# A change to a kernel

A Trainium2 kernel in Tile. Each change is traced through the code before it is run; then its result is given, and at the end why.

## The inputs

From the reference program:

~~~python
D_MODEL = 2048
BATCH = 1
SEQ = 256
DEPTH = 1
DEC_BATCH = 8
DEC_SEQ = 8
PAST_LEN = 1024
PAGE_SIZE = 128
D_CONV = D_MODEL // 2
CONV_WIDTH = 3
HEAD_DIM = 64
N_HEADS = (D_MODEL // 2) // HEAD_DIM
N_KV_HEADS = N_HEADS // 4
GROUP = N_HEADS // N_KV_HEADS
D_ATTN = N_HEADS * HEAD_DIM
D_KV = N_KV_HEADS * HEAD_DIM
WINDOW = 128
NUM_BUCKETS = 32
MAX_DISTANCE = 128
D_FF = -(-8 * D_MODEL // (3 * 256)) * 256
EPS = 1e-6
SPLIT_SIZES = (D_CONV, D_CONV, D_CONV, D_ATTN, D_KV, D_KV, D_MODEL, D_MODEL)
D_IN_PROJ = 3 * D_CONV + D_ATTN + 2 * D_KV + 2 * D_MODEL
kernel_name = 'hybrid_shortconv_swa_sink_decoder_step'
_drawn_inputs = setup_inputs
def setup_inputs(seed: int = 0) -> dict:
    key = jax.random.key(seed)
    ks = jax.random.split(key, 20)
    f32 = jnp.float32
    wc = min(WINDOW, PAST_LEN)
    def nrm(k, shape, scale):
        return jax.random.normal(k, shape, f32) * scale
    return {
        'x_prompt': nrm(ks[0], (BATCH, SEQ, D_MODEL), 1.0),
        'x_sample': nrm(ks[1], (DEC_BATCH, DEC_SEQ, D_MODEL), 1.0),
        'cache_k': nrm(ks[2], (DEPTH, DEC_BATCH, wc, N_KV_HEADS, HEAD_DIM), 1.0),
        'cache_v': nrm(ks[3], (DEPTH, DEC_BATCH, wc, N_KV_HEADS, HEAD_DIM), 1.0),
        'state_conv': nrm(ks[4], (DEPTH, DEC_BATCH, CONV_WIDTH - 1, D_CONV), 1.0),
        'rel_bias': nrm(ks[5], (NUM_BUCKETS, N_HEADS), 0.5),
        'w_in': nrm(ks[6], (DEPTH, D_MODEL, D_IN_PROJ), D_MODEL ** -0.5),
        'w_conv': nrm(ks[7], (DEPTH, CONV_WIDTH, D_CONV), CONV_WIDTH ** -0.5),
        'w_conv_out': nrm(ks[8], (DEPTH, D_CONV, D_MODEL), D_CONV ** -0.5),
        'sinks': nrm(ks[9], (DEPTH, N_HEADS), 0.5),
        'w_attn_out': nrm(ks[10], (DEPTH, D_ATTN, D_MODEL), D_ATTN ** -0.5),
        'w_o': nrm(ks[11], (DEPTH, D_MODEL, D_MODEL), D_MODEL ** -0.5),
        'g_mix': 1.0 + nrm(ks[12], (DEPTH, D_MODEL), 0.02),
        'g_ffn': 1.0 + nrm(ks[13], (DEPTH, D_MODEL), 0.02),
        'w_gate': nrm(ks[14], (DEPTH, D_MODEL, D_FF), D_MODEL ** -0.5),
        'w_up': nrm(ks[15], (DEPTH, D_MODEL, D_FF), D_MODEL ** -0.5),
        'w_down': nrm(ks[16], (DEPTH, D_FF, D_MODEL), D_FF ** -0.5),
        'g_final': 1.0 + nrm(ks[17], (D_MODEL,), 0.02),
    }
def setup_inputs(seed=0):
    import zlib
    import numpy as np
    out = dict(_drawn_inputs(seed))
    spreads = {}
    factors = {'sinks': 8.0, 'g_ffn': 4.149, 'g_final': 2.825}
    for name, (base, spread) in spreads.items():
        noise = np.random.default_rng([zlib.crc32(name.encode()), seed]).standard_normal(out[name].shape)
        drawn = base * np.exp(spread * noise) if base else spread * noise
        out[name] = __import__('jax').numpy.asarray(drawn.astype(out[name].dtype))
    for name, factor in factors.items():
        out[name] = (out[name] * factor).astype(out[name].dtype)
    return out
~~~

## The kernel

This version passes the check below. Parts that the changes do not touch are left out, as marked.

~~~python
import math
from contextlib import ExitStack
import concourse.bass as bass
import concourse.tile as tile
from concourse import mybir
from concourse._compat import with_exitstack
F32 = mybir.dt.float32
F32R = mybir.dt.float32r
AF = mybir.ActivationFunctionType
ALU = mybir.AluOpType
AX = mybir.AxisListType
PSUM = bass.MemoryType.PSUM
D = 2048
TP, NB, TS = 256, 8, 8
T = TP + NB * TS
DC = 1024
NH, NKV, HD, GRP = 16, 4, 64, 4
DKV = NKV * HD
WIN = 128
NBK = 32
FF = 5632
EPS = 1e-6
NEG = -1.0e30
P = 128
KC = D // P
CW = 256
KT = 4
O_B, O_C, O_H, O_Q = 0, DC, 2 * DC, 3 * DC
O_K = O_Q + NH * HD
O_V = O_K + DKV
O_GC = O_V + DKV
O_GA = O_GC + D
EL = 384
TOK = [(0, 128), (128, 128), (256, 64)]
@with_exitstack
def hybrid_layer(ctx: ExitStack, tc: tile.TileContext, a: dict, o: list):
    nc = tc.nc
    y_p, y_s, nk_p, nv_p, ncv_p, nk_s, nv_s, ncv_s = o
    w_in = a["w_in"][0]
    w_co = a["w_conv_out"][0]
    w_ao = a["w_attn_out"][0]
    w_o = a["w_o"][0]
    w_g = a["w_gate"][0]
    w_u = a["w_up"][0]
    w_d = a["w_down"][0]
    cst = ctx.enter_context(tc.tile_pool(name="cst", bufs=1))
    wp = ctx.enter_context(tc.tile_pool(name="wp", bufs=3))
    wk = ctx.enter_context(tc.tile_pool(name="wk", bufs=2))
    acc = ctx.enter_context(tc.tile_pool(name="acc", bufs=4, space=PSUM))
    aux = ctx.enter_context(tc.tile_pool(name="aux", bufs=4, space=PSUM))
    dr = ctx.enter_context(tc.tile_pool(name="dr", bufs=1, space=bass.MemoryType.DRAM))
    def ps_acc(name):
        return acc.tile([P, 512], F32, tag="acc", name=name)
    def ps_aux(name):
        return aux.tile([P, 512], F32, tag="aux", name=name)
    uid = [0]
    def u(s):
        uid[0] += 1
        return f"{s}_{uid[0]}"
    def after(*marks):
        es = ExitStack()
        for m in marks:
            es.enter_context(tc.issue_after(m.ins))
        return es
    UL = TP + 2 + NB * (TS + 2)
    def tmp(tag, name):
        return wk.tile([P, UL], F32, tag=tag, name=u(name))
    def raw_tile():
        return wp.tile([P, KT, CW], F32, tag="wraw", name=u("wraw"), bufs=4)
    def part_tiles():
        hi = wp.tile([P, KT, CW], F32R, tag="whi", name=u("whi"), bufs=3)
        lo = wp.tile([P, KT, CW], F32R, tag="wlo", name=u("wlo"), bufs=3)
        return hi, lo
    def split_to(hi, lo, src):
        last["hi"] = nc.scalar.activation(hi, src, AF.Copy)
        last["lo"] = nc.vector.tensor_sub(lo, src, hi.bitcast(F32))
    def load_cols(w, k0, n, c0, behind=()):
        raw = raw_tile()
        nc.sync.dma_start(
            raw[:, :n, :],
            w[k0 * P:(k0 + n) * P, c0:c0 + CW].rearrange("(k p) n -> p k n", p=P),
        )
        hi, lo = part_tiles()
        with after(*behind):
            split_to(hi[:, :n, :], lo[:, :n, :], raw[:, :n, :])
        return hi, lo
    side_work = [None]
    pending = []
    last = {}
    def tick():
        if side_work[0] is not None:
            with after(*last.values()):
                next(side_work[0], None)
    def product(load, nk, xh, xl, name, tiles=None, loaded=None, before=None):
        ps = [ps_acc(u(name)) for _ in range(2)]
        k0 = 0
        for n in tiles or [min(KT, nk - k) for k in range(0, nk, KT)]:
            hi, lo = load(k0, n)
            if loaded:
                loaded()
            order = [(k, c) for k in range(n) for c in range(2)]
            if k0 + n == nk:
                order.sort(key=lambda kc: kc[1])
            for k, c in order:
                kc = k0 + k
                if before and c == 0:
                    before(kc)
                for i, (w, x) in enumerate(((hi, xh), (hi, xl), (lo, xh))):
                    last["mm"] = nc.tensor.matmul(
                        ps[c][:, :T], w[:, k, c * P:(c + 1) * P], x(kc),
                        start=(kc == 0 and i == 0), stop=(kc == nk - 1 and i == 2),
                    )
            k0 += n
            while pending:
                with after(last["lo"]):
                    pending.pop(0)()
            tick()
        return ps
    def flip(ap):
        *rest, (step, n) = ap.ap
        return bass.AP(ap.tensor, ap.offset + (n - 1) * step, [*rest, (-step, n)])
    ident = cst.tile([P, P], F32, name="ident")
    nc.gpsimd.memset(ident, 0.0)
    ident_in = nc.gpsimd.affine_select(
        out=ident, in_=ident, compare_op=ALU.not_equal, fill=1.0, base=0, pattern=[[-1, P]],
        channel_multiplier=1,
    )
    ones = cst.tile([P, P], F32, name="ones")
    nc.vector.memset(ones, 1.0)
    busy = cst.tile([P, 512], mybir.dt.bfloat16, name="busy")
    nc.vector.memset(busy, 1.0)
    vecs = cst.tile([P, 56], F32, name="vecs")
# ... lines 133 to 135 left out
    st_sb = cst.tile([P, 8, 2 * NB], F32, name="st_sb")
    sink_bc = cst.tile([P, NH], F32, name="sink_bc")
    nsink = cst.tile([P, NH], F32, name="nsink")
    sink_s = cst.tile([P, 1], F32, name="sink_s")
    bias_s = cst.tile([P, WIN + TS], F32, name="bias_s")
    blk = cst.tile([64, NB], F32, name="blk")
    rb = cst.tile([P, T], F32, name="rb")
    rbsq = cst.tile([P, T], F32, name="rbsq")
    rbq = cst.tile([P, T], F32, name="rbq")
    def rstd_of(ss, shape, name, pool, out=None):
        v = pool.tile(shape, F32, tag=f"rs_v{shape[1]}", name=u(name))
        nc.vector.tensor_scalar(v, ss, 1.0 / D, EPS, op0=ALU.mult, op1=ALU.add)
        return inv_root(v, shape, name, pool, out)
    def inv_root(v, shape, name, pool, out=None):
        s = pool.tile(shape, F32, tag=f"rs_s{shape[1]}", name=u(name))
        r = pool.tile(shape, F32, tag=f"rs_r{shape[1]}", name=u(name))
        nc.scalar.activation(s, v, AF.Sqrt)
        nc.vector.reciprocal(r, s)
        nc.vector.scalar_tensor_tensor(s, r, -0.5, r, op0=ALU.mult, op1=ALU.mult)
        nc.vector.tensor_mul(s, s, v)
        out = r if out is None else out
        nc.vector.scalar_tensor_tensor(out, s, 1.5, r, op0=ALU.add, op1=ALU.mult)
        return out
    xp = ctx.enter_context(tc.tile_pool(name="xp", bufs=1))
    xh_t = xp.tile([P, KC, T], F32R, tag="xh", name="xh_t")
    xl_t = xp.tile([P, KC, T], F32R, tag="xl", name="xl_t")
    hT = xp.tile([P, KC, T], F32, name="hT")
    e_scr = dr.tile([NH, EL], F32, name="e_scr")
    def xh(kc):
        return xh_t[:, kc, :]
    def xl(kc):
        return xl_t[:, kc, :]
    def in_pair(c0, name, **kw):
        return product(lambda k0, n: load_cols(w_in, k0, n, c0), KC, xh, xl, name, **kw)
    zp = ExitStack()
    zz = zp.enter_context(tc.tile_pool(name="zz", bufs=1, side="right"))
    qs = zz.tile([P, 2, NB, GRP * TS], F32, name="qs")
    kT = zz.tile([P, 2, T], F32, name="kT")
    vT = zz.tile([P, 2, T], F32, name="vT")
    vn = [zz.tile([P, DKV], F32, name=f"vn{t}") for t in range(3)]
    sp = ExitStack()
    st = sp.enter_context(tc.tile_pool(name="st", bufs=1))
    vrow = st.tile([56, P], F32, name="vrow")
    xs = [st.tile([P, D], F32, name=f"x{t}") for t in range(3)]
    nc.vector.memset(xs[2][64:, :], 0.0)
    XB = [2, 2, 4, 4, 4]
    def x_load(i):
        cs = slice(sum(XB[:i]) * P, sum(XB[:i + 1]) * P)
        for t, (t0, tn) in enumerate(TOK):
            src = a["x_prompt"][0, t0:t0 + tn, :] if t < 2 else a["x_sample"].flatten_outer_dims()
            eng = nc.scalar if i == 0 and t == 1 else nc.sync
            eng.dma_start(xs[t][:tn, cs], src[:, cs])
# ... lines 188 to 190 left out
    for _ in range(9):
# ... lines 192 to 196 left out
    def x_prep(kc):
        pt = ps_aux(u("pt"))
        for t in range(3):
            nc.tensor.transpose(pt[:, t * P:(t + 1) * P], xs[t][:, kc * P:(kc + 1) * P], ident)
        m1 = nc.scalar.activation(xh_t[:, kc, :], pt[:, :T], AF.Copy, scale=g_mix[:, kc:kc + 1])
        m2 = nc.vector.scalar_tensor_tensor(
            xl_t[:, kc, :], pt[:, :T], g_mix[:, kc:kc + 1], xh_t[:, kc, :].bitcast(F32),
            op0=ALU.mult, op1=ALU.subtract,
        )
        mark[kc] = (m1, m2)
        nc.vector.tensor_copy(hT[:, kc, :], pt[:, :T])
    CK = 2 * DKV
    def load_kv(k0, n):
        raw = wp.tile([P, KT // 2, CK], F32, tag="wraw", name=u("wraw"), bufs=4)
        nc.sync.dma_start(
            raw[:, :n, :], w_in[k0 * P:(k0 + n) * P, O_K:O_K + CK].rearrange("(k p) n -> p k n", p=P)
        )
        hi = wp.tile([P, KT // 2, CK], F32R, tag="whi", name=u("whi"), bufs=3)
        lo = wp.tile([P, KT // 2, CK], F32R, tag="wlo", name=u("wlo"), bufs=3)
        with after(*((vecs_in,) if k0 == 0 else mark[k0])):
            split_to(hi[:, :n, :], lo[:, :n, :], raw[:, :n, :])
        return hi, lo
    def kv_product(tiles, x_after):
        ps = [ps_acc(u("kv")) for _ in range(4)]
        k0 = 0
# ... lines 222 to 234 left out
                    last["mm"] = nc.tensor.matmul(
                        ps[c][:, :T], w[:, k, c * P:(c + 1) * P], x(kc),
                        start=(kc == 0 and m == 0), stop=(kc == KC - 1 and m == 2),
                    )
# ... lines 239 to 241 left out
    srow = st.tile([2 * NB, DC], F32, name="srow")
    rel = st.tile([NBK, NH], F32, name="rel")
    oh = st.tile([NBK, WIN], F32, name="oh")
# ... lines 245 to 254 left out
    ss = st.tile([P, 3, 4], F32, name="ss")
    nc.vector.memset(ss, 0.5)
    def squares(h):
        for t, (t0, tn) in enumerate(TOK):
            junk = wk.tile([P, 512], F32, tag="junk", name=u("junk"), bufs=1)
            nc.scalar.activation(
                junk[:tn, :], xs[t][:tn, h * 512:(h + 1) * 512], AF.Square, accum_out=ss[:tn, t, h:h + 1]
            )
    def start_rest():
# ... lines 264 to 275 left out
        e_sb = st.tile([NH, EL], F32, name="e_sb")
# ... lines 277 to 292 left out
        s3 = st.tile([P, 3], F32, name="s3")
        nc.vector.tensor_reduce(s3, ss, axis=AX.X, op=ALU.add)
# ... lines 295 to 297 left out
        for t, (t0, tn) in enumerate(TOK):
            dg = st.tile([P, P], F32, name=f"dg{t}")
# ... lines 300 to 304 left out
    side_work[0] = start_rest()
    ps_kv = kv_product([1, 1] + [2] * 7, {0: (1,), 1: (2,), 3: (3,), 4: (4,)})
    for _ in side_work[0]:
# ... lines 308 to 314 left out
    yy = yp.enter_context(tc.tile_pool(name="yy", bufs=1))
    cv_h = yy.tile([P, 8, T], F32R, name="cv_h")
    cv_l = yy.tile([P, 8, T], F32R, name="cv_l")
    at_h = yy.tile([P, 8, T], F32R, name="at_h")
    at_l = yy.tile([P, 8, T], F32R, name="at_l")
    g18 = yy.tile([P, 8, 2 + 2 * NB], F32, name="g18")
    pr_p = ExitStack()
    pr = pr_p.enter_context(tc.tile_pool(name="pr", bufs=1, side="right"))
    q_sb = pr.tile([P, 8, TP], F32, name="q_sb")
    def kv_natural(t):
        t0, tn = TOK[t]
# ... lines 326 to 332 left out
        if t > 0:
            kn = zz.tile([P, DKV], F32, tag="kn", name=u("kn"), bufs=2)
# ... lines 335 to 343 left out
    def cache_shift():
        for dst, s in ((nk_s, a["cache_k"]), (nv_s, a["cache_v"])):
            with after(mark["q"]):
                nc.sync.dma_start(
                    dst[0, :, 0:WIN - TS].rearrange("b t h d -> b (t h d)"),
                    s[0, :, TS:WIN].rearrange("b t h d -> b (t h d)"),
                )
    PARTS = ((0, 0, WIN), (1, WIN, 3 * WIN))
    def bias_load(kv, gp):
        bias = pr.tile([P, 2, 2 * WIN], F32, tag="bias", name=u("bias"), bufs=2)
        nc.gpsimd.dma_start(
            bias,
            bass.AP(
                e_scr.tensor, e_scr.offset + (kv * GRP + gp * 2) * EL, [[1, P], [EL, 2], [1, 2 * WIN]]
            ),
        )
        return bias
    def prompt_scores(kv, gp, bias):
        j, par = kv // 2, kv % 2
        rows = slice(par * 64, par * 64 + 64)
        s = pr.tile([P, 2, 3 * WIN], F32, tag="s", name=u("s"), bufs=3)
# ... lines 365 to 381 left out
    def prompt_softmax(kv, gp, s):
        h0 = kv * GRP + gp * 2
        mx = wk.tile([P, 2, 2], F32, tag="mx", name=u("mx"))
        den = wk.tile([P, 2, 2], F32, tag="den", name=u("den"))
        es = wk.tile([P, 2, 2], F32, tag="es", name=u("es"))
        for i, k0, k1 in PARTS:
# ... lines 388 to 393 left out
        for i, k0, k1 in PARTS:
# ... lines 395 to 401 left out
    def prompt_norm(s, den, es):
        nc.vector.tensor_add(den, den, es)
        nc.vector.reciprocal(den, den)
        for i, k0, k1 in PARTS:
            for gi in range(2):
                nc.vector.tensor_scalar(
                    s[:, gi, k0:k1], s[:, gi, k0:k1], den[:, i, gi:gi + 1], None, op0=ALU.mult
                )
    def prompt_pt(s):
        pt = pr.tile([P, 3, 2 * WIN], F32, tag="pT", name=u("pT"), bufs=3)
        pa, pb = ps_aux(u("pp")), ps_aux(u("pp"))
        for gi in range(2):
            for kb in range(3):
                o0 = (kb % 2) * 256 + gi * WIN
                nc.tensor.transpose(
                    (pa if kb < 2 else pb)[:, o0:o0 + WIN], s[:, gi, kb * WIN:(kb + 1) * WIN], ident
                )
        nc.scalar.activation(pt[:, 0:2, :], pa.rearrange("p (b q) -> p b q", b=2), AF.Copy)
        nc.vector.tensor_copy(pt[:, 2, :], pb[:, 0:256])
        return pt
# ... lines 422 to 431 left out
        src = po.rearrange("p (b g q) -> p g b q", b=2, g=2)
# ... lines 433 to 438 left out
        units = [(j * 2 + par, gp) for j in range(2) for gp in range(2) for par in range(2)]
# ... lines 440 to 460 left out
    def sample_attention(sm):
        def keys(b):
            ck = sm.tile([P, DKV], F32, tag="ckv", name=u("ck"), bufs=4)
            nc.gpsimd.dma_start(ck, a["cache_k"][0, b].rearrange("t h d -> t (h d)"))
            return ck
        def keys_t(b, ck):
            kf = sm.tile([P, 2, W2], F32, tag="kf", name=u("kf"), bufs=3)
            pk = ps_aux(u("pck"))
            for j in range(2):
                nc.tensor.transpose(pk[:, j * P:(j + 1) * P], ck[:, j * P:(j + 1) * P], ident)
            nc.scalar.activation(kf[:, :, 0:WIN], pk[:, 0:256].rearrange("p (j k) -> p j k", j=2), AF.Copy)
            nc.scalar.activation(kf[:, :, WIN:W2], kT[:, :, TP + b * TS:TP + (b + 1) * TS], AF.Copy)
            return kf
        s = sm.tile([P, NB, W2], F32, name="s_s")
        cks = {b: keys(b) for b in range(2)}
        yield
        ps, base, kfs = None, 0, {}
# ... lines 478 to 502 left out
        def vals(b):
            cv = sm.tile([P, DKV], F32, tag="ckv", name=u("cv"), bufs=4)
            nc.gpsimd.dma_start(cv, a["cache_v"][0, b].rearrange("t h d -> t (h d)"))
            return cv
        cvs = {b: vals(b) for b in range(4)}
        mx = wk.tile([P, NB], F32, tag="smx", name="smx")
        den = wk.tile([P, NB], F32, tag="sden", name="sden")
        es = wk.tile([P, NB], F32, tag="ses", name="ses")
        nc.vector.tensor_reduce(mx, s, axis=AX.X, op=ALU.max)
# ... lines 512 to 524 left out
        pn = sm.tile([P, NB, TS], F32, name="pnew")
        nc.vector.tensor_copy(pn, s[:, :, WIN:W2])
        yield
        ptw = sm.tile([P, NB * P], F32, name="ptw")
# ... lines 529 to 535 left out
        pns = sm.tile([64, P], F32, name="pns")
        nc.vector.tensor_copy(pns, pp[:64, 0:P])
        ptn = sm.tile([64, NB, P], F32, name="ptn")
# ... lines 539 to 574 left out
    def kv_work():
        for t in range(3):
            kv_natural(t)
            yield
        cache_shift()
        yield
    def attention():
        yield from prompt_attention()
        pr_p.close()
        with tc.tile_pool(name="sm", bufs=1, side="right") as sm:
            yield from sample_attention(sm)
    def load_q(j, gp):
        def load(k0, n):
            raw = raw_tile()
            for two in range(2):
                c0 = O_Q + j * 512 + two * 256 + gp * P
                mark["q"] = nc.sync.dma_start(
                    raw[:, :n, two * P:(two + 1) * P],
                    w_in[k0 * P:(k0 + n) * P, c0:c0 + P].rearrange("(k p) n -> p k n", p=P),
                )
            hi, lo = part_tiles()
            for g in range(2):
                src = raw[:, :n, :].rearrange("p k (two g d) -> p k two g d", two=2, g=2)[:, :, :, g]
                dst = [
                    w[:, :n, g * P:(g + 1) * P].rearrange("p k (two d) -> p k two d", two=2) for w in (hi, lo)
                ]
                split_to(dst[0], dst[1], src)
            return hi, lo
        return load
    def q_out(j, gp, ps):
        for c in range(2):
            g = gp * 2 + c
            nc.vector.tensor_mul(q_sb[:, j * 4 + g, :], ps[c][:, :TP], rbq[:, :TP])
            nc.vector.tensor_mul(
                qs[:, j, :, g * TS:(g + 1) * TS], ps[c][:, TP:T].rearrange("p (b t) -> p b t", b=NB),
                rbq[:, TP:T].rearrange("p (b t) -> p b t", b=NB),
            )
    side_work[0] = kv_work()
# ... lines 613 to 616 left out
    side_work[0] = attention()
    for cp in range(4):
        c_sb = []
        ps = in_pair(O_C + cp * CW, "C")
        for c in range(2):
            t = tmp("ta", "csb")
            nc.vector.tensor_mul(t[:, :T], ps[c][:, :T], rbsq)
            c_sb.append(t)
        ps = in_pair(O_H + cp * CW, "H")
        conv = []
        for c in range(2):
            ch = cp * 2 + c
            ue = tmp("tb", "ue")
            us = ue[:, TP + 2:UL].rearrange("p (b t) -> p b t", b=NB)
            nc.gpsimd.memset(ue[:, 0:2], 0.0)
            nc.gpsimd.tensor_copy(us[:, :, 0:2], st_sb[:, ch, :].rearrange("p (b j) -> p b j", b=NB))
            nc.vector.tensor_mul(ue[:, 2:TP + 2], ps[c][:, :TP], c_sb[c][:, :TP])
            nc.vector.tensor_mul(
                us[:, :, 2:], ps[c][:, TP:T].rearrange("p (b t) -> p b t", b=NB),
                c_sb[c][:, TP:T].rearrange("p (b t) -> p b t", b=NB),
            )
            nc.gpsimd.tensor_copy(g18[:, ch, 0:2], ue[:, TP:TP + 2])
            nc.gpsimd.tensor_copy(g18[:, ch, 2:].rearrange("p (b j) -> p b j", b=NB), us[:, :, TS:])
            cv = tmp("tc", "cv")
            n = UL - 2
            nc.scalar.activation(cv[:, :n], ue[:, 0:n], AF.Copy, scale=wcv[:, ch:ch + 1])
            for jj in (1, 2):
                nc.vector.scalar_tensor_tensor(
                    cv[:, :n], ue[:, jj:jj + n], wcv[:, jj * 8 + ch:jj * 8 + ch + 1], cv[:, :n],
                    op0=ALU.mult, op1=ALU.add,
                )
            cs = cv[:, TP + 2:UL].rearrange("p (b t) -> p b t", b=NB)[:, :, 0:TS]
            nc.gpsimd.tensor_tensor(cv[:, :TP], cv[:, :TP], rb[:, :TP], op=ALU.mult)
            nc.gpsimd.tensor_tensor(cs, cs, rb[:, TP:T].rearrange("p (b t) -> p b t", b=NB), op=ALU.mult)
            conv.append((cv, cs))
        ps = in_pair(O_B + cp * CW, "B")
        for c in range(2):
            ch = cp * 2 + c
            cv, cs = conv[c]
            t = tmp("td", "bc")
            nc.vector.tensor_mul(t[:, :TP], ps[c][:, :TP], cv[:, :TP])
            nc.vector.tensor_mul(
                t[:, TP:T].rearrange("p (b t) -> p b t", b=NB),
                ps[c][:, TP:T].rearrange("p (b t) -> p b t", b=NB), cs,
            )
            split_to(cv_h[:, ch, :], cv_l[:, ch, :], t[:, :T])
    left = sum(1 for _ in side_work[0])
    assert left == 0, left
    side_work[0] = None
    zp.close()
    mp_ = ExitStack()
    mm = mp_.enter_context(tc.tile_pool(name="mm", bufs=1, side="right"))
    m_h = mm.tile([P, KC, T], F32R, name="m_h")
    m_l = mm.tile([P, KC, T], F32R, name="m_l")
    n18 = mm.tile([2 + 2 * NB, DC], F32, name="n18")
    def conv_state():
        for h in range(2):
            pg = ps_aux(u("pg"))
            for i in range(4):
                nc.tensor.transpose(pg[:18, i * P:(i + 1) * P], g18[:, h * 4 + i, :], ident)
            nc.vector.tensor_copy(n18[:, h * 512:(h + 1) * 512], pg[:18, :])
            yield
        nc.gpsimd.dma_start(ncv_p[0, 0], n18[0:2, :])
        nc.gpsimd.dma_start(ncv_s[0].rearrange("b j d -> (b j) d"), n18[2:18, :])
        yield
    side_work[0] = conv_state()
    def load_ao(c0):
        def load(k0, n):
            j = k0 // KT
            raw = raw_tile()
            for par in range(2):
                r0 = (2 * j + par) * GRP * HD
                nc.sync.dma_start(
                    raw[par * 64:(par + 1) * 64, :, :],
                    w_ao[r0:r0 + GRP * HD, c0:c0 + CW].rearrange("(g d) n -> d g n", d=HD),
                )
            hi, lo = part_tiles()
            split_to(hi, lo, raw)
            return hi, lo
        return load
    for mp in range(8):
        c0 = mp * CW
        sg = {}
        for nm, off, tag in (("gc", O_GC, "ta"), ("ga", O_GA, "tb")):
            ps = in_pair(off + c0, nm)
            for c in range(2):
                t = tmp(tag, nm)[:, :T]
                nc.vector.tensor_mul(t, ps[c][:, :T], rb)
                nc.scalar.activation(t, t, AF.Sigmoid)
                sg[nm, c] = t
        ps = product(
            lambda k0, n: load_cols(w_co, k0, n, c0), 8,
            lambda k: cv_h[:, k, :], lambda k: cv_l[:, k, :], "yc",
        )
        for c in range(2):
            nc.vector.tensor_mul(sg["gc", c], ps[c][:, :T], sg["gc", c])
        ps = product(
            load_ao(c0), 8, lambda k: at_h[:, k, :], lambda k: at_l[:, k, :], "ya",
        )
        for c in range(2):
            t = sg["ga", c]
            nc.vector.tensor_mul(t, ps[c][:, :T], t)
            nc.vector.tensor_add(t, t, sg["gc", c])
            split_to(m_h[:, mp * 2 + c, :], m_l[:, mp * 2 + c, :], t)
    yp.close()
    hp = ctx.enter_context(tc.tile_pool(name="hp", bufs=1))
    hacc = hp.tile([P, T], F32, name="hacc")
    rb2 = hp.tile([P, T], F32, name="rb2")
    hh_t = xp.tile([P, KC, T], F32R, tag="xh", name="hh_t")
    hl_t = xp.tile([P, KC, T], F32R, tag="xl", name="hl_t")
    for mp in range(8):
        c0 = mp * CW
        ps = product(
            lambda k0, n: load_cols(w_o, k0, n, c0), KC,
            lambda k: m_h[:, k, :], lambda k: m_l[:, k, :], "wo",
        )
        for c in range(2):
            k = mp * 2 + c
            nc.vector.tensor_add(hT[:, k, :], ps[c][:, :T], hT[:, k, :])
            nc.scalar.activation(hh_t[:, k, :], hT[:, k, :], AF.Copy, scale=g_ffn[:, k:k + 1])
            nc.vector.scalar_tensor_tensor(
                hl_t[:, k, :], hT[:, k, :], g_ffn[:, k:k + 1], hh_t[:, k, :].bitcast(F32),
                op0=ALU.mult, op1=ALU.subtract,
            )
            if k == 0:
                nc.gpsimd.tensor_tensor(hacc, hT[:, k, :], hT[:, k, :], op=ALU.mult)
            else:
                t = tmp("tc", "sq")[:, :T]
                nc.gpsimd.tensor_tensor(t, hT[:, k, :], hT[:, k, :], op=ALU.mult)
                nc.gpsimd.tensor_tensor(hacc, hacc, t, op=ALU.add)
    mp_.close()
    fp = ctx.enter_context(tc.tile_pool(name="fp", bufs=1))
    op = ctx.enter_context(tc.tile_pool(name="op", bufs=1))
    FH = (24, 20)
    for half in range(2):
        f0 = 0 if half == 0 else FH[0]
        nf = FH[half]
        a_h = fp.tile([P, FH[0], T], F32R, tag="ah", name=u("a_h"))
        a_l = fp.tile([P, FH[0], T], F32R, tag="al", name=u("a_l"))
        for fpair in range(nf // 2):
            c0 = (f0 + fpair * 2) * P
            psg = product(
                lambda k0, n: load_cols(w_g, k0, n, c0), KC,
                lambda k: hh_t[:, k, :], lambda k: hl_t[:, k, :], "fg",
            )
            if half == 0 and fpair == 0:
                pss = ps_aux("pss2")
                nc.tensor.matmul(pss[:, :T], ones, hacc, start=True, stop=True)
                rstd_of(pss[:, :T], [P, T], "r2", hp, out=rb2)
            gs = []
            for c in range(2):
                t, t2 = tmp("ta", "gs")[:, :T], tmp("tb", "sg")[:, :T]
                nc.vector.tensor_mul(t, psg[c][:, :T], rb2)
                nc.scalar.activation(t2, t, AF.Sigmoid)
                nc.vector.tensor_mul(t, t, t2)
                nc.vector.tensor_mul(t, t, rb2)
                gs.append(t)
            psu = product(
                lambda k0, n: load_cols(w_u, k0, n, c0), KC,
                lambda k: hh_t[:, k, :], lambda k: hl_t[:, k, :], "fu",
            )
            for c in range(2):
                nc.vector.tensor_mul(gs[c], psu[c][:, :T], gs[c])
                split_to(a_h[:, fpair * 2 + c, :], a_l[:, fpair * 2 + c, :], gs[c])
        if half == 1:
            ya = xp.tile([P, 2, D], F32, tag="xh", name="ya")
            yb = xp.tile([P, 2, D], F32, tag="xl", name="yb")
            y_sb = [ya[:, 0, :], ya[:, 1, :], yb[:, 0, :]]
            gfb = yb[:, 1, :]
            nc.gpsimd.dma_start(gfb, a["g_final"].partition_broadcast(P))
            ssf = op.tile([P, 3, KC], F32, name="ssf")
            nc.vector.memset(ssf, 1.0)
            s15 = op.tile([P, 3], F32, name="s15")
            def y_part(k, pt):
                for t, (t0, tn) in enumerate(TOK):
                    ks = slice(k * P, (k + 1) * P)
                    nc.vector.tensor_mul(y_sb[t][:tn, ks], pt[:tn, t * P:(t + 1) * P], gfb[:tn, ks])
            warm = op.tile([P, 1], F32, name="warm")
            nc.scalar.activation(warm, ones[:, 0:1], AF.Sqrt)
        for mp in range(8):
            c0 = mp * CW
            ps = product(
                lambda k0, n: load_cols(w_d, f0 + k0, n, c0), nf,
                lambda k: a_h[:, k, :], lambda k: a_l[:, k, :], "dn",
            )
            for c in range(2):
                k = mp * 2 + c
                nc.vector.tensor_add(hT[:, k, :], hT[:, k, :], ps[c][:, :T])
            if half == 1:
                pc = [ps_aux(u("fa")) for _ in range(2)]
                for c in range(2):
                    k = mp * 2 + c
                    for t, (t0, tn) in enumerate(TOK):
                        nc.tensor.transpose(pc[c][:tn, t * P:(t + 1) * P], hT[:, k, t0:t0 + tn], ident)
                for c in range(2):
                    k = mp * 2 + c
                    for t, (t0, tn) in enumerate(TOK):
                        jk = tmp("td", "jk")
                        nc.scalar.activation(
                            jk[:tn, :P], pc[c][:tn, t * P:(t + 1) * P], AF.Square,
                            accum_out=ssf[:tn, t, k:k + 1],
                        )
                    if k == KC - 2:
                        nc.vector.tensor_reduce(s15, ssf[:, :, 0:KC - 1], axis=AX.X, op=ALU.add)
                        nc.vector.tensor_scalar(s15, s15, 1.0 / D, EPS, op0=ALU.mult, op1=ALU.add)
                    if mp < 7:
                        y_part(k, pc[c])
    vf = op.tile([P, 3], F32, name="vf")
    nc.vector.scalar_tensor_tensor(vf, ssf[:, :, KC - 1], 1.0 / D, s15, op0=ALU.mult, op1=ALU.add)
    rf = inv_root(vf, [P, 3], "rf", op)
    for t, (t0, tn) in enumerate(TOK):
        dst = y_p[0, t0:t0 + tn, :] if t < 2 else y_s.flatten_outer_dims()
        r = rf[:tn, t:t + 1]
        e0 = (KC - 2) * P
        cuts = (0, 384, 1024, e0) if t == 0 else (0, 1024, e0)
        for i, (a0, a1) in enumerate(zip(cuts[:-1], cuts[1:])):
            y = y_sb[t][:tn, a0:a1]
            if i % 2 == 0:
                nc.vector.tensor_scalar(y, y, r, None, op0=ALU.mult)
            else:
                nc.scalar.activation(y, y, AF.Copy, scale=r)
            if a1 < e0:
                nc.sync.dma_start(dst[:, a0:a1], y)
        for c in range(2):
            ks = slice(e0 + c * P, e0 + (c + 1) * P)
            nc.vector.scalar_tensor_tensor(
                y_sb[t][:tn, ks], pc[c][:tn, t * P:(t + 1) * P], r, gfb[:tn, ks], op0=ALU.mult, op1=ALU.mult
            )
        nc.sync.dma_start(dst[:, 1024:D], y_sb[t][:tn, 1024:D])
_INS = ['x_prompt', 'x_sample', 'cache_k', 'cache_v', 'state_conv', 'rel_bias', 'w_in', 'w_conv',
        'w_conv_out', 'sinks', 'w_attn_out', 'w_o', 'g_mix', 'g_ffn', 'w_gate', 'w_up', 'w_down', 'g_final']
_OUTS = [(1, TP, D), (NB, TS, D), (1, 1, WIN, NKV, HD), (1, 1, WIN, NKV, HD), (1, 1, 2, DC),
         (1, NB, WIN, NKV, HD), (1, NB, WIN, NKV, HD), (1, NB, 2, DC)]
def _bucket(dist):
    half = NBK // 2
    if dist < half:
        return dist
    return min(half + int(math.log(dist / half) / math.log(WIN / half) * (NBK - half)), NBK - 1)
def kernel(**inputs):
    import numpy as _np
    import concourse.bacc as _bacc
    import concourse.tile as _tile
    from concourse import mybir as _mybir
    from concourse.bass_utils import run_bass_kernel_spmd as _run
    onehot = _np.zeros((NBK, WIN), _np.float32)
    for c in range(WIN):
        onehot[_bucket(c), c] = 1.0
    block = _np.zeros((64, NB), _np.float32)
    for r in range(64):
        block[r, r // TS] = 1.0
    nc = _bacc.Bacc("TRN2", target_bir_lowering=False, num_devices=1)
    arrays, args, outs = {}, {}, []
    for name, v in [(n, inputs[n]) for n in _INS] + [("c_onehot", onehot), ("c_block", block)]:
        v = _np.ascontiguousarray(v)
        arrays[f"in_{name}_dram"] = v
        args[name] = nc.dram_tensor(f"in_{name}_dram", v.shape, _mybir.dt.from_np(v.dtype), kind="ExternalInput").ap()
    for i, shape in enumerate(_OUTS):
        outs.append(nc.dram_tensor(f"out_{i}_dram", shape, F32, kind="ExternalOutput").ap())
    with _tile.TileContext(nc) as tc:
        hybrid_layer(tc, args, outs)
    r = _run(nc, [arrays], core_ids=[0])
    return tuple(r.results[0][f"out_{i}_dram"] for i in range(len(_OUTS)))
~~~

## The check

Each version is built for the chip and then run in the instruction-level simulator with its race detector on. The run must end, and the outputs must be finite and agree with the reference within bounds. A version can fail by a data race, a semaphore race, a deadlock, NaN or inf, wrong values, a read of memory that it has not written, or a refusal by the build. The simulator fills memory that was never written with NaN and refuses most reads of bytes that still belong to an earlier tile. Tile gives a tile its slot at its first write; tiles of one tag take their slots in the order in which the code first writes them, while other ready work may be reordered; a deadlock over slots is found when the kernel is built.

## Change 1, to the kernel above

~~~diff
--- before.py
+++ after.py
@@ -32,6 +32,10 @@
 O_GA = O_GC + D
 EL = 384
 TOK = [(0, 128), (128, 128), (256, 64)]
+PIECES = (16, 16, 12)
+KP = 2
+SW = 512
+SUMS = ("T1", "T3", "T2", "T4")
 @with_exitstack
 def hybrid_layer(ctx: ExitStack, tc: tile.TileContext, a: dict, o: list):
     nc = tc.nc
@@ -42,7 +46,7 @@
     w_o = a["w_o"][0]
     w_g = a["w_gate"][0]
     w_u = a["w_up"][0]
-    w_d = a["w_down"][0]
+    w_d = {n: a["w_down"][i] for i, n in enumerate(("B11", "B12", "B21", "B22"))}
     cst = ctx.enter_context(tc.tile_pool(name="cst", bufs=1))
     wp = ctx.enter_context(tc.tile_pool(name="wp", bufs=3))
     wk = ctx.enter_context(tc.tile_pool(name="wk", bufs=2))
@@ -80,6 +84,7 @@
             raw[:, :n, :],
             w[k0 * P:(k0 + n) * P, c0:c0 + CW].rearrange("(k p) n -> p k n", p=P),
         )
+        last["raw"] = raw
         hi, lo = part_tiles()
         with after(*behind):
             split_to(hi[:, :n, :], lo[:, :n, :], raw[:, :n, :])
@@ -89,7 +94,7 @@
     last = {}
     def tick():
         if side_work[0] is not None:
-            with after(*last.values()):
+            with after(*(last[k] for k in ("hi", "lo", "mm") if k in last)):
                 next(side_work[0], None)
     def product(load, nk, xh, xl, name, tiles=None, loaded=None, before=None):
         ps = [ps_acc(u(name)) for _ in range(2)]
@@ -119,6 +124,45 @@
     def flip(ap):
         *rest, (step, n) = ap.ap
         return bass.AP(ap.tensor, ap.offset + (n - 1) * step, [*rest, (-step, n)])
+    NP_ = FF // P // (2 * KP)
+    w_s = {
+        (n, g, i): dr.tile([P, KP * SW], F32, name=f"{n}_{g}_{i}")
+        for n in SUMS for g in range(2) for i in range(NP_)
+    }
+    pace = cst.tile([1, 2], F32, name="pace")
+    def flat(ap):
+        return ap.rearrange("p n -> (p n)").rearrange("(a b) -> a b", b=2048)
+    def block(n, g, i):
+        return w_s[n, g, i] if n in SUMS else w_d[n][g, i]
+    def sum_steps():
+        units = []
+        k0 = 0
+        for nf in PIECES:
+            n = nf // (2 * KP)
+            units += [(g, i) for g in range(2) for i in range(k0, k0 + n)]
+            k0 += n
+        stages = []
+        for dst, first, second in (
+            ("T1", "B11", "B12"), ("T3", "B22", "B12"), ("T2", "T1", "B22"), ("T4", "T2", "B21"),
+        ):
+            stages += [(dst, first, False), (dst, second, True)]
+        for s in range(len(units) + len(stages) - 1):
+            for x in reversed(range(len(stages))):
+                if 0 <= s - x < len(units):
+                    g, i = units[s - x]
+                    yield stages[x], g, i
+    sums = sum_steps()
+    def sum_step():
+        step = next(sums, None)
+        if step is None:
+            return
+        (dst, src, add), g, i = step
+        p = nc.gpsimd.tensor_copy(pace, last["raw"][0:1, 0, 0:2])
+        with after(p):
+            if add:
+                nc.gpsimd.dma_start(flat(block(dst, g, i)), flat(block(src, g, i)), accum_op=ALU.add, max_dma_last_dim=8192)
+            else:
+                nc.gpsimd.dma_start(flat(block(dst, g, i)), flat(block(src, g, i)))
     ident = cst.tile([P, P], F32, name="ident")
     nc.gpsimd.memset(ident, 0.0)
     ident_in = nc.gpsimd.affine_select(
@@ -679,7 +723,17 @@
         nc.gpsimd.dma_start(ncv_p[0, 0], n18[0:2, :])
         nc.gpsimd.dma_start(ncv_s[0].rearrange("b j d -> (b j) d"), n18[2:18, :])
         yield
-    side_work[0] = conv_state()
+    def gate_work():
+        yield from conv_state()
+        while True:
+            sum_step()
+            yield
+    def sum_work():
+        while True:
+            sum_step()
+            yield
+            yield
+    side_work[0] = gate_work()
     def load_ao(c0):
         def load(k0, n):
             j = k0 // KT
@@ -722,8 +776,19 @@
     hp = ctx.enter_context(tc.tile_pool(name="hp", bufs=1))
     hacc = hp.tile([P, T], F32, name="hacc")
     rb2 = hp.tile([P, T], F32, name="rb2")
+    hr = hp.tile([P, 2, D], F32, name="hr")
+    hs = hp.tile([P, D], F32, name="hs")
+    nc.gpsimd.memset(hs[64:, :], 0.0)
     hh_t = xp.tile([P, KC, T], F32R, tag="xh", name="hh_t")
     hl_t = xp.tile([P, KC, T], F32R, tag="xl", name="hl_t")
+    side_work[0] = sum_work()
+    def h_rows(k):
+        ks = slice(k * P, (k + 1) * P)
+        pt = ps_aux(u("hr"))
+        for t, (t0, tn) in enumerate(TOK):
+            nc.tensor.transpose(pt[:tn, t * P:(t + 1) * P], hT[:, k, t0:t0 + tn], ident)
+        nc.scalar.activation(hr[:, :, ks], pt[:, 0:TP].rearrange("p (t n) -> p t n", t=2), AF.Copy)
+        nc.scalar.activation(hs[:64, ks], pt[:64, TP:TP + P], AF.Copy)
     for mp in range(8):
         c0 = mp * CW
         ps = product(
@@ -744,22 +809,120 @@
                 t = tmp("tc", "sq")[:, :T]
                 nc.gpsimd.tensor_tensor(t, hT[:, k, :], hT[:, k, :], op=ALU.mult)
                 nc.gpsimd.tensor_tensor(hacc, hacc, t, op=ALU.add)
+            pending.append(lambda k=k: h_rows(k))
     mp_.close()
     fp = ctx.enter_context(tc.tile_pool(name="fp", bufs=1))
     op = ctx.enter_context(tc.tile_pool(name="op", bufs=1))
-    FH = (24, 20)
-    for half in range(2):
-        f0 = 0 if half == 0 else FH[0]
-        nf = FH[half]
-        a_h = fp.tile([P, FH[0], T], F32R, tag="ah", name=u("a_h"))
-        a_l = fp.tile([P, FH[0], T], F32R, tag="al", name=u("a_l"))
+    NK = max(PIECES) // 2
+    a_h = fp.tile([P, 7, NK, P], F32R, name="a_h")
+    a_l = fp.tile([P, 5, NK, P], F32R, name="a_l")
+    sf = fp.tile([P, 8, P], F32, name="sf")
+    xf = fp.tile([P, 3, 64], F32, name="xf")
+    A_OF = {"P1": 0, "P2": 1, "Q4": 2, "Q5": 3, "P6": 4, "P7": 5, "Q3": 6}
+    def staging():
+        t = xp.tile([P, KC * T], F32R, tag="hT", name="stage")
+        sa = t[:, 0:3 * NK * P].rearrange("p (v k n) -> p v k n", v=3, k=NK)
+        al2 = t[:, 3 * NK * P:5 * NK * P].rearrange("p (v k n) -> p v k n", v=2, k=NK)
+        return sa, al2
+    made = []
+    def a_parts(kk):
+        sa, al2 = made[0]
+        nc.vector.tensor_sub(sf[:, 3, :], sf[:, 7, :], sf[:, 2, :])
+        nc.vector.tensor_sub(sf[:, 5, :], sf[:, 0, :], sf[:, 7, :])
+        nc.vector.tensor_sub(sf[:, 4, :], sf[:, 3, :], sf[:, 0, :])
+        nc.vector.tensor_add(sf[:, 6, :], sf[:, 1, :], sf[:, 4, :])
+        nc.vector.tensor_sub(xf[:, 2, :], xf[:, 1, :], xf[:, 0, :])
+        nc.scalar.activation(a_h[:, :, kk, :], sf[:, 0:7, :], AF.Copy)
+        nc.vector.tensor_sub(a_l[:, :, kk, :], sf[:, 0:5, :], a_h[:, 0:5, kk, :].bitcast(F32))
+        nc.vector.tensor_sub(al2[:, :, kk, :], sf[:, 5:7, :], a_h[:, 5:7, kk, :].bitcast(F32))
+        nc.scalar.activation(sa[:, :, kk, 0:64], xf, AF.Copy)
+        nc.vector.tensor_sub(sa[:, :, kk, 64:P], xf, sa[:, :, kk, 0:64].bitcast(F32))
+    def a_store(c, ps, g):
+        dst = sf[:, 0:8:7, :] if c == 0 else sf[:, 1:3, :]
+        nc.vector.tensor_mul(
+            dst, ps[:, 0:TP].rearrange("p (t n) -> p t n", t=2), g[:, 0:TP].rearrange("p (t n) -> p t n", t=2)
+        )
+        nc.vector.tensor_mul(xf[:, c, :], ps[:, TP:T], g[:, TP:T])
+    def load_rows(name, g, i):
+        raw = wp.tile([P, KP, SW], F32, tag="wraw", name=u("wraw"), bufs=4)
+        nc.sync.dma_start(raw, block(name, g, i).rearrange("p (k n) -> p k n", k=KP))
+        last["raw"] = raw
+        hi = wp.tile([P, KP, SW], F32R, tag="whi", name=u("whi"), bufs=3)
+        lo = wp.tile([P, KP, SW], F32R, tag="wlo", name=u("wlo"), bufs=3)
+        split_to(hi, lo, raw)
+        return hi, lo
+    ORDER = (
+        ("P2", "B21", 1, "a"), ("P1", "B11", 0, "a"), ("P6", "T2", None, None), ("Q5", "T1", None, None),
+        ("P7", "T3", 0, "b"), ("Q3", "B22", 2, "b"), ("Q4", "T4", None, None),
+    )
+    usum = fp.tile([P, SW], F32, name="usum")
+    def merge(prod, b, n1, n2):
+        add, sub = nc.vector.tensor_add, nc.vector.tensor_sub
+        if prod == "P2":
+            add(hr[:, 0, n1], hr[:, 0, n1], b)
+        elif prod == "P1":
+            nc.scalar.activation(usum, b, AF.Copy)
+            add(hr[:, 0, n1], hr[:, 0, n1], usum)
+        elif prod == "P6":
+            add(usum, usum, b)
+            sub(hr[:, 0, n2], hr[:, 0, n2], usum)
+        elif prod == "Q5":
+            add(hr[:, :, n2], hr[:, :, n2], b.unsqueeze(1).to_broadcast([P, 2, SW]))
+        elif prod == "P7":
+            add(usum, usum, b)
+            sub(hr[:, 1, n2], hr[:, 1, n2], usum)
+            add(hr[:, 1, n1], hr[:, 1, n1], usum)
+        elif prod == "Q3":
+            add(hr[:, 0, n2], hr[:, 0, n2], b)
+        else:
+            add(hr[:, 1, n1], hr[:, 1, n1], b)
+    def down(g, k0, nk, done):
+        sa, al2 = made[0]
+        samp = {"a": ps_aux(u("na")), "b": ps_aux(u("nb"))}
+        n1 = slice(g * 2 * SW, (g * 2 + 1) * SW)
+        n2 = slice((g * 2 + 1) * SW, (g * 2 + 2) * SW)
+        seen = set()
+        for prod, name, xv, side in ORDER:
+            b, v = ps_acc(u(prod)), A_OF[prod]
+            for i in range(nk // KP):
+                hi, lo = load_rows(name, g, k0 // KP + i)
+                for j in range(KP):
+                    kk = i * KP + j
+                    first, end = kk == 0, kk == nk - 1
+                    xh_, xl_ = a_h[:, v, kk, :], a_l[:, v, kk, :] if v < 5 else al2[:, v - 5, kk, :]
+                    for m, (x, w) in enumerate(((xh_, hi), (xl_, hi), (xh_, lo))):
+                        last["mm"] = nc.tensor.matmul(
+                            b, x, w[:, j, :],
+                            start=(first and m == 0), stop=(end and m == 2),
+                        )
+                    if xv is not None:
+                        for m, w in enumerate((hi, lo)):
+                            last["mm"] = nc.tensor.matmul(
+                                samp[side], sa[:, xv, kk, :], w[:, j, :],
+                                start=(first and m == 0 and side not in seen),
+                                stop=(end and m == 1 and name in ("B11", "B22")),
+                            )
+                while pending:
+                    with after(last["lo"]):
+                        pending.pop(0)()
+                tick()
+            if xv is not None:
+                seen.add(side)
+            merge(prod, b, n1, n2)
+            if prod in ("P1", "Q3"):
+                ns = n1 if prod == "P1" else n2
+                nc.vector.tensor_add(hs[:, ns], hs[:, ns], samp[side])
+            done(g, prod, n1, n2)
+    f0 = 0
+    for piece, nf in enumerate(PIECES):
         for fpair in range(nf // 2):
             c0 = (f0 + fpair * 2) * P
             psg = product(
                 lambda k0, n: load_cols(w_g, k0, n, c0), KC,
                 lambda k: hh_t[:, k, :], lambda k: hl_t[:, k, :], "fg",
             )
-            if half == 0 and fpair == 0:
+            if f0 == 0 and fpair == 0:
+                made.append(staging())
                 pss = ps_aux("pss2")
                 nc.tensor.matmul(pss[:, :T], ones, hacc, start=True, stop=True)
                 rstd_of(pss[:, :T], [P, T], "r2", hp, out=rb2)
@@ -776,73 +939,72 @@
                 lambda k: hh_t[:, k, :], lambda k: hl_t[:, k, :], "fu",
             )
             for c in range(2):
-                nc.vector.tensor_mul(gs[c], psu[c][:, :T], gs[c])
-                split_to(a_h[:, fpair * 2 + c, :], a_l[:, fpair * 2 + c, :], gs[c])
-        if half == 1:
-            ya = xp.tile([P, 2, D], F32, tag="xh", name="ya")
-            yb = xp.tile([P, 2, D], F32, tag="xl", name="yb")
-            y_sb = [ya[:, 0, :], ya[:, 1, :], yb[:, 0, :]]
-            gfb = yb[:, 1, :]
+                a_store(c, psu[c], gs[c])
+            a_parts(fpair)
+        final = piece == len(PIECES) - 1
+        if final:
+            gt = xp.tile([P, KC * T], F32, tag="xh", name="gt")
+            gfb = gt[:, 0:D]
+            hb = gt[:64, D:2 * D]
             nc.gpsimd.dma_start(gfb, a["g_final"].partition_broadcast(P))
-            ssf = op.tile([P, 3, KC], F32, name="ssf")
+            ssf = op.tile([P, 3, 4], F32, name="ssf")
             nc.vector.memset(ssf, 1.0)
-            s15 = op.tile([P, 3], F32, name="s15")
-            def y_part(k, pt):
-                for t, (t0, tn) in enumerate(TOK):
-                    ks = slice(k * P, (k + 1) * P)
-                    nc.vector.tensor_mul(y_sb[t][:tn, ks], pt[:tn, t * P:(t + 1) * P], gfb[:tn, ks])
             warm = op.tile([P, 1], F32, name="warm")
             nc.scalar.activation(warm, ones[:, 0:1], AF.Sqrt)
-        for mp in range(8):
-            c0 = mp * CW
-            ps = product(
-                lambda k0, n: load_cols(w_d, f0 + k0, n, c0), nf,
-                lambda k: a_h[:, k, :], lambda k: a_l[:, k, :], "dn",
-            )
-            for c in range(2):
-                k = mp * 2 + c
-                nc.vector.tensor_add(hT[:, k, :], hT[:, k, :], ps[c][:, :T])
-            if half == 1:
-                pc = [ps_aux(u("fa")) for _ in range(2)]
-                for c in range(2):
-                    k = mp * 2 + c
-                    for t, (t0, tn) in enumerate(TOK):
-                        nc.tensor.transpose(pc[c][:tn, t * P:(t + 1) * P], hT[:, k, t0:t0 + tn], ident)
-                for c in range(2):
-                    k = mp * 2 + c
-                    for t, (t0, tn) in enumerate(TOK):
-                        jk = tmp("td", "jk")
-                        nc.scalar.activation(
-                            jk[:tn, :P], pc[c][:tn, t * P:(t + 1) * P], AF.Square,
-                            accum_out=ssf[:tn, t, k:k + 1],
-                        )
-                    if k == KC - 2:
-                        nc.vector.tensor_reduce(s15, ssf[:, :, 0:KC - 1], axis=AX.X, op=ALU.add)
-                        nc.vector.tensor_scalar(s15, s15, 1.0 / D, EPS, op0=ALU.mult, op1=ALU.add)
-                    if mp < 7:
-                        y_part(k, pc[c])
-    vf = op.tile([P, 3], F32, name="vf")
-    nc.vector.scalar_tensor_tensor(vf, ssf[:, :, KC - 1], 1.0 / D, s15, op0=ALU.mult, op1=ALU.add)
-    rf = inv_root(vf, [P, 3], "rf", op)
-    for t, (t0, tn) in enumerate(TOK):
-        dst = y_p[0, t0:t0 + tn, :] if t < 2 else y_s.flatten_outer_dims()
-        r = rf[:tn, t:t + 1]
-        e0 = (KC - 2) * P
-        cuts = (0, 384, 1024, e0) if t == 0 else (0, 1024, e0)
-        for i, (a0, a1) in enumerate(zip(cuts[:-1], cuts[1:])):
-            y = y_sb[t][:tn, a0:a1]
-            if i % 2 == 0:
-                nc.vector.tensor_scalar(y, y, r, None, op0=ALU.mult)
-            else:
-                nc.scalar.activation(y, y, AF.Copy, scale=r)
-            if a1 < e0:
-                nc.sync.dma_start(dst[:, a0:a1], y)
-        for c in range(2):
-            ks = slice(e0 + c * P, e0 + (c + 1) * P)
-            nc.vector.scalar_tensor_tensor(
-                y_sb[t][:tn, ks], pc[c][:tn, t * P:(t + 1) * P], r, gfb[:tn, ks], op0=ALU.mult, op1=ALU.mult
-            )
-        nc.sync.dma_start(dst[:, 1024:D], y_sb[t][:tn, 1024:D])
+        def square(src, dst):
+            jk = wk.tile([P, 512], F32, tag="junk", name=u("jk"), bufs=1)
+            nc.scalar.activation(jk[:src.shape[0], :], src, AF.Square, accum_out=dst)
+        def scaled(y, ns):
+            nc.vector.tensor_mul(y[:, ns], y[:, ns], gfb[:y.shape[0], ns])
+        def done(g, prod, n1, n2):
+            if not final:
+                return
+            t, ns = {"P1": (0, n1), "P7": (1, n2), "Q3": (0, n2), "Q4": (1, n1)}.get(prod, (None, None))
+            if t is not None:
+                c = ns.start // SW
+                square(hr[:, t, ns], ssf[:, t, c:c + 1])
+                if (g, prod) != (1, "Q4"):
+                    scaled(hr[:, t, :], ns)
+            if prod in ("P1", "Q3"):
+                c = ns.start // SW
+                nc.sync.dma_start(hb[:, ns], hs[64:, ns])
+                nc.vector.tensor_add(hs[:64, ns], hs[:64, ns], hb[:, ns])
+                square(hs[:64, ns], ssf[:64, 2, c:c + 1])
+                scaled(hs[:64, :], ns)
+            if (g, prod) == (1, "Q3"):
+                finish(0, hr[:, 0, :], y_p[0, 0:P, :], P)
+                finish(2, hs[:64, :], y_s.flatten_outer_dims(), 64)
+        def root(t, n):
+            s1 = op.tile([P, 1], F32, tag="s1", name=u("s1"), bufs=3)
+            v1 = op.tile([P, 1], F32, tag="v1", name=u("v1"), bufs=3)
+            nc.vector.tensor_reduce(s1[:n], ssf[:n, t, :], axis=AX.X, op=ALU.add)
+            nc.vector.tensor_scalar(v1[:n], s1[:n], 1.0 / D, EPS, op0=ALU.mult, op1=ALU.add)
+            return v1
+        def finish(t, y, dst, n):
+            r = inv_root(root(t, n), [P, 1], f"rf{t}", op)[:n]
+            for i in range(2):
+                ns = slice(i * 1024, (i + 1) * 1024)
+                if i == 0:
+                    nc.vector.tensor_scalar(y[:, ns], y[:, ns], r, None, op0=ALU.mult)
+                else:
+                    nc.scalar.activation(y[:, ns], y[:, ns], AF.Copy, scale=r)
+                nc.sync.dma_start(dst[:, ns], y[:, ns])
+        side_work[0] = None
+        for g in range(2):
+            down(g, f0 // 2, nf // 2, done)
+        side_work[0] = sum_work()
+        f0 += nf
+    r = inv_root(root(1, P), [P, 1], "rf1", op)
+    y, dst = hr[:, 1, :], y_p[0, P:TP, :]
+    last_cols = slice(2 * SW, 3 * SW)
+    nc.vector.scalar_tensor_tensor(y[:, last_cols], y[:, last_cols], r, gfb[:, last_cols], op0=ALU.mult, op1=ALU.mult)
+    nc.scalar.activation(y[:, 0:SW], y[:, 0:SW], AF.Copy, scale=r)
+    nc.sync.dma_start(dst[:, last_cols], y[:, last_cols])
+    nc.sync.dma_start(dst[:, 0:SW], y[:, 0:SW])
+    nc.vector.tensor_scalar(y[:, SW:2 * SW], y[:, SW:2 * SW], r, None, op0=ALU.mult)
+    nc.scalar.activation(y[:, 3 * SW:D], y[:, 3 * SW:D], AF.Copy, scale=r)
+    nc.sync.dma_start(dst[:, SW:2 * SW], y[:, SW:2 * SW])
+    nc.sync.dma_start(dst[:, 3 * SW:D], y[:, 3 * SW:D])
 _INS = ['x_prompt', 'x_sample', 'cache_k', 'cache_v', 'state_conv', 'rel_bias', 'w_in', 'w_conv',
         'w_conv_out', 'sinks', 'w_attn_out', 'w_o', 'g_mix', 'g_ffn', 'w_gate', 'w_up', 'w_down', 'g_final']
 _OUTS = [(1, TP, D), (NB, TS, D), (1, 1, WIN, NKV, HD), (1, 1, WIN, NKV, HD), (1, 1, 2, DC),
@@ -866,7 +1028,9 @@
         block[r, r // TS] = 1.0
     nc = _bacc.Bacc("TRN2", target_bir_lowering=False, num_devices=1)
     arrays, args, outs = {}, {}, []
-    for name, v in [(n, inputs[n]) for n in _INS] + [("c_onehot", onehot), ("c_block", block)]:
+    w_d = _np.asarray(inputs["w_down"]).reshape(FF // P // (2 * KP), KP, 2, P, 2, 2, SW)
+    laid = {"w_down": w_d.transpose(2, 5, 4, 0, 3, 1, 6).reshape(4, 2, FF // P // (2 * KP), P, KP * SW)}
+    for name, v in [(n, laid.get(n, inputs[n])) for n in _INS] + [("c_onehot", onehot), ("c_block", block)]:
         v = _np.ascontiguousarray(v)
         arrays[f"in_{name}_dram"] = v
         args[name] = nc.dram_tensor(f"in_{name}_dram", v.shape, _mybir.dt.from_np(v.dtype), kind="ExternalInput").ap()
~~~

### Trace

1. The hunks in order:
- Constants `PIECES`, `KP`, `SW`, `SUMS`. `w_d` becomes four DRAM views, B11 to B22.
- `load_cols` records `last["raw"]`; `tick` now picks only hi, lo and mm.
- 4·2·11 = 88 DRAM tiles `w_s`, a cst tile `pace`, and the `sum_step` generator of copying and accumulating DMAs on GpSimd.
- `gate_work` and `sum_work` replace `conv_state` as side work.
- hp gains `hr` and `hs`; `h_rows` is queued in `pending`.
- fp gets new `a_h`, `a_l`, `sf`, `xf` and `usum`; `stage` takes the hT tag in xp.
- `down`, `merge` and `ORDER` replace the old down projection with seven products.
- The final norm becomes `done`, `root` and `finish`.
- The host lays `w_down` out anew.

2. Host layout. The reshape gives (i 11, k 2, half 2, p, g 2, cc 2, n). The transpose gives (half, cc, g, i, p, k, n), reshaped to (4, 2, 11, 128, 1024). Index 0..3 is half·2+cc, matching B11, B12, B21, B22. Row pair kk = 2i+k pairs an even chunk of 128 with an odd one, as `a_store` does with c = 0 and 1. For the last piece `f0 // 2` = 16, `k0 // KP` = 8, and 6/2 = 3 blocks end at 11. Indices fit.

3. Algebra. `sf[:, 0:8:7, :]` holds A11 (0) and A21 (7); `sf[:, 1:3, :]` holds A12 and A22. Then sf3 = A21−A22, sf5 = A11−A21, sf4 = sf3−A11, sf6 = A12+sf4. `SUMS` are T1 = B11+B12, T3 = B22+B12, T2 = T1+B22, T4 = T2+B21.
- C11 = P2+P1 is right.
- C12 = −(P1+P6)+Q5+Q3 reduces to A11·B12+A12·B22.
- After P7, usum = A21·B11−A22·(B11+B12+B22). Adding Q4 gives C21, and Q5−usum gives C22.
- Samples: side a is x1·B21+x0·B11; side b is x0·T3+(x1−x0)·B22 = x0·B12+x1·B22.

All four blocks and both sample halves come out.

4. Are the sums traced before they are read? There are 22 units and 8 stages, so 176 steps. Gate ticks: 8·(4+4+2+2) = 96, less 3 for `conv_state`, leave 93. The wo loop has 32 ticks, half of them steps: 16. Piece 0 has 64 ticks, so 32 steps: 141 in all. Units 0..7 need s up to 14: 28+64 = 92. Piece 1 needs 28+128 = 156 and has 173. Piece 2 needs 176 and has 197. Every block has its writes before its load in the code. Each accumulating stage trails its copy by one s, and Tile tracks the accesses to each `dr.tile`, so the wait on completion that the Trainium skill (DMA: Bandwidth & Descriptors) demands before another access to accumulated bytes is generated. Accumulation is issued from GpSimd, the only engine that page allows for it.

5. `last["raw"]` is not updated in `load_ao`. Can `pace` read a recycled slot? After the last yc load r, the ya loads are r+1 and r+2, with ticks reading r. wraw has 4 slots, and r+4 is traced later, after `load_cols` has renewed the mark. The read is traced before the reuse. Closed.

6. Staging. hT's last readers are `h_rows(14)` and `h_rows(15)`, popped in the first "fg" product. `made.append(staging())` follows that product, and the first write is in `a_parts`. Sizes: 5·8·128 = 5120 = KC·T. `gt` takes tag xh after the last "fu" product of the last piece. No slot cycle shows.

7. Space in the FFN, bytes per partition, in 32-byte units.
- Printed cst: 7392 with `pace`. wp: 16384+12288+12288 = 40960.
- wk: four tags of 1376·2 = 11008, junk 2048, small ones 384: 13440. xp: 61440.
- hp: 2560+24576+3840 = 30976. fp: 28672+20480+4096+768+2048 = 56064. op: about 352.

The total is 210624 against about 208 KiB, leaving about 2,200. Hidden lines could add a little, but nothing printed exceeds the limit.

8. PSUM. In `down`, aux holds two `samp` banks of 4; acc takes one `b` at a time. `seen` keeps `start` to the first matmul of each side, so the second product adds to the first. All outputs are 512 fp32, one bank. Each vector operation has only one PSUM input. `hs[:, ns]` receives 128 rows: high parts of x in 0..63 and low parts in 64..127. Rows 64.. are zeroed first by `nc.gpsimd.memset(hs[64:, :], 0.0)`, and rows 0..63 come from `h_rows`. Written before read.

9. Final norm of the samples. `nc.sync.dma_start(hb[:, ns], hs[64:, ns])` moves the low rows to partitions 0..63, and the add follows. `ssf` is set to 1.0 on all rows, then its squares columns are overwritten for the rows in use. For g = 1, Q3, all four columns of t = 0 and t = 2 have been filled, so `finish` comes at the right time.

10. Are all rows that `inv_root` reads written? `root(t, n)` makes a new `v1 = op.tile([P, 1], ...)` and writes `nc.vector.tensor_scalar(v1[:n], s1[:n], ...)`, then `return v1`, the whole tile. `finish(0, ..., P)` has n = 128, so every row is written. `finish(2, hs[:64, :], ..., 64)` has n = 64: rows 0..63 only. The call is `inv_root(root(t, n), [P, 1], f"rf{t}", op)[:n]`; the cut `[:n]` applies to the result. Inside, s is `[P, 1]` and `nc.scalar.activation(s, v, AF.Sqrt)` takes v whole, 128 partitions.

11. Does anything fill rows 64..127 of that v1? The tag is v1 with bufs=3, and each call makes its own tile. The memsets cover `ssf` and `hs`, not v1. If the tile took slot 0 again, those rows would hold the t = 0 tile's bytes. In a fresh slot they lie in op, at the high end of the left stack, about 210 KB up, where right-side pools such as zz and mm lay earlier. So rows 64..127 are another tile's bytes or never written; either way the read is not of v1's own data. `nc.vector.tensor_mul(s, s, v)` reads the same rows again. The old code wrote `vf` on all 128 rows, so it had no such read. The suspicion stands on every schedule.

12. Remaining places. The tail uses `root(1, P)`, all rows written. `[:n]` on r keeps the bad rows out of the outputs, so finite outputs would be possible, but the read itself happens first. `rs_s1` and `rs_r1` have one slot each, and the readers of r for t = 0 are traced before t = 2 starts.

13. Weighing. Space is tight but fits on the printed lines; the riskiest DRAM accesses are ordered by tile tracking. The one certain fault is the Sqrt read of `v1` rows 64..127 in `finish(2, ...)`, near the end of the run. The expected failure is a refused read of unwritten or earlier-tile bytes.

Verdict before the run: it reads memory that it has not written, or goes out of bounds (chance of passing: 5 in 100).

### Result

The version read memory that it had not written, or went out of bounds.

~~~text
RuntimeError: Attempt to read data for sbuf tensor v1_2206_16471 (id: 1933) accessed memory that's partially uninitialized
~~~

## Trying a fix

Steps 10 and 11 found this fault. Tensor `v1_2206_16471` is the `v1` of `finish(2, ...)`: `root` writes rows 0 to 63, while `inv_root` reads all 128, first in the Sqrt. `ssf` is already set to 1.0 on every row, so `root` can fill its tiles completely, as the old `vf` was.

~~~diff
--- before.py
+++ after.py
@@ -978,6 +978,6 @@
             s1 = op.tile([P, 1], F32, tag="s1", name=u("s1"), bufs=3)
             v1 = op.tile([P, 1], F32, tag="v1", name=u("v1"), bufs=3)
-            nc.vector.tensor_reduce(s1[:n], ssf[:n, t, :], axis=AX.X, op=ALU.add)
-            nc.vector.tensor_scalar(v1[:n], s1[:n], 1.0 / D, EPS, op0=ALU.mult, op1=ALU.add)
+            nc.vector.tensor_reduce(s1, ssf[:, t, :], axis=AX.X, op=ALU.add)
+            nc.vector.tensor_scalar(v1, s1, 1.0 / D, EPS, op0=ALU.mult, op1=ALU.add)
             return v1
         def finish(t, y, dst, n):
~~~

For t = 2, rows 64 to 127 of `ssf` keep 1.0, so their sum is 4 and `v1` holds a positive finite value there. `[:n]` still removes those rows from the result. No tile or byte is added, and t = 0 and 1 compute as before. The remaining risk is a fault hidden behind the stop, in the tail after `finish(2, ...)` or in the comparison of values; the algebra recounts correctly. Chance of passing: 88 in 100.

The patched version passed the check.

The pass bears out the cause and the patch cures it: all 128 rows of each `v1` now have a writer, with values derived from the `ssf` memset. It was not run on a chip. No overlap and no part of the change is given up; only `root`'s argument `n` is left without use. The forecast's hidden fault did not appear. The code shows no other place to mend.

## Why change 1 failed

The rule that decides the case comes from the stated check: every byte that an instruction like this Sqrt reads must have been written, even where its result is thrown away. Before the change `inv_root` read its input whole as well, but `vf` was written on all partitions, from the memset `ssf` and a full `s15`.

On a chip (not run) only the checker objects: each `[P, 1]` operation here is elementwise per partition, the Trainium skill describes VectorE partitions as independent lanes, and `r` keeps rows 0..63 alone.

The trace in hindsight. Step 10 decided it, by setting `v1[:n]` against the whole `v` that `inv_root` reads. Step 11 confirmed that nothing fills rows 64..127.

Step 4 overstates two of its needs, one of them in "Piece 1 needs 28+128 = 156". Units 8..15 finish at s = 22. Steps s = 0..6 give 28, s = 7..21 give 120, and s = 22 gives 7, because there is no unit 22: 155 through s = 22. As x runs in reverse, unit 15's last stage is the first step of s = 22, so 149 suffice; likewise units 0..7 need 85, not 92. The 141 and 173 available still cover them.

Step 11's placing of `op` where `zz` and `mm` lay earlier was a guess. The message says that bytes counted as uninitialized. The pass of the patched version found no fault in the sums, staging, space or PSUM use of steps 3 to 9.

To carry over. When a change writes only `tile[:n]` of a new tile, follow the tile into every instruction and helper that receives it uncut. Slicing the helper's result does not narrow the reads inside it.
